# A change to a kernel

A Trainium2 kernel in raw Bass. Each change is traced through the code before it is run; then its result is given, and at the end why.

## The inputs

From the reference program:

~~~python
D_MODEL = 1024
BATCH = 1
SEQ = 512
DEPTH = 1
DEC_BATCH = 8
DEC_SEQ = 1
PAST_LEN = 4096
PAGE_SIZE = 128
D_MIX = D_MODEL
D_POOL = D_MIX // 4
D_CONV = D_MIX // 4
D_LRU = D_MIX // 2
D_IN = D_POOL + 2 * D_CONV + 2 * D_LRU
SPLITS = (D_POOL, D_POOL + D_CONV, D_POOL + 2 * D_CONV, D_POOL + 2 * D_CONV + D_LRU)
POOL_WINDOWS = (2, 4, 8, 16)
N_POOL_GROUPS = len(POOL_WINDOWS)
POOL_GROUP = D_POOL // N_POOL_GROUPS
POOL_BUF = max(POOL_WINDOWS) - 1
CONV_WIDTH = 31
CONV_BUF = CONV_WIDTH - 1
LRU_CONV_WIDTH = 4
LRU_BUF = LRU_CONV_WIDTH - 1
LRU_HEADS = 8
LRU_HEAD_DIM = D_LRU // LRU_HEADS
LRU_C = 8.0
N_EXPERTS = 32
TOP_K = 4
D_FF = D_MODEL
SWIGLU_ALPHA = 1.702
SWIGLU_LIMIT = 7.0
MOE_BLOCK = 128
RMS_EPS = 1e-6
LN_EPS = 1e-5
kernel_name = "hybrid_pool_conformer_rglru_moe_decoder_step"
~~~

The reference program's inputs, by name, type and shape:

~~~text
x_prompt: float32 [1, 512, 1024]
x_sample: float32 [8, 1, 1024]
state_pool: float32 [1, 8, 15, 256]
state_conv: float32 [1, 8, 30, 256]
state_lru_conv: float32 [1, 8, 3, 512]
state_lru_h: float32 [1, 8, 512]
c_prompt: float32 [1, 1024]
c_sample: float32 [8, 1024]
ada_w: float32 [1, 1024, 6144]
ada_b: float32 [1, 6144]
norm1_g: float32 [1, 1024]
w_in: float32 [1, 1024, 1792]
pool_w: float32 [1, 4, 64, 64]
pool_scale: float32 [1, 256]
conv_dw: float32 [1, 31, 256]
conv_b: float32 [1, 256]
conv_ln_g: float32 [1, 256]
conv_ln_b: float32 [1, 256]
lru_conv_w: float32 [1, 4, 512]
lru_conv_b: float32 [1, 512]
lru_wa: float32 [1, 8, 64, 64]
lru_ba: float32 [1, 512]
lru_wx: float32 [1, 8, 64, 64]
lru_bx: float32 [1, 512]
lru_lambda: float32 [1, 512]
w_out: float32 [1, 1024, 1024]
norm2_g: float32 [1, 1024]
router_w: float32 [1, 1024, 32]
router_b: float32 [1, 32]
moe_w_gate: float32 [1, 32, 1024, 1024]
moe_b_gate: float32 [1, 32, 1024]
moe_w_up: float32 [1, 32, 1024, 1024]
moe_b_up: float32 [1, 32, 1024]
moe_w_down: float32 [1, 32, 1024, 1024]
moe_b_down: float32 [1, 32, 1024]
final_g: float32 [1024]
~~~

## The kernel

This version passes the check below. Parts that the changes do not touch are left out, as marked.

~~~python
from contextlib import ExitStack
import concourse.bass as bass
# ... lines 3 to 8 stand in the diff
ACT = mybir.ActivationFunctionType
AX = mybir.AxisListType
P = 128
D = 1024
KC = D // P
SEQ, NB = 512, 8
TOK = SEQ + NB
TT = SEQ // P + 1
ROWS = [P] * (TT - 1) + [NB]
NC = NB + 1
D_POOL, D_CONV, D_LRU = 256, 256, 512
D_IN = D_POOL + 2 * D_CONV + 2 * D_LRU
PB, CB, LB = 15, 30, 3
CW, LW = 31, 4
E, K, DFF = 32, 4, 1024
BY_PE = (0, 2, 2, 3, 3)
XTRA = 24
MAIN = 24
COLS = MAIN + XTRA
CH = 2048
R_LO, R_HI = 8, 4
ADA_A = 8
WIN = D_IN // 256
ADA_B = 16
WOUT = 4
C_WIN, C_ADAB, C_WOUT = ADA_A, ADA_A + WIN, ADA_A + WIN + ADA_B
# ... lines 35 to 43 left out
WIDTH = [width_of(r) for r in ORDER]
BLOCKS = {2: (64,), 3: (64, 32), 4: (64, 64), 5: (64, 64, 32)}
# ... lines 46 to 61 left out
    flat = [(s - 1, t) for s in range(E + 1) for t in turns[s]]
    return [[(n,) + t for n, (c, t) in enumerate(flat) if c == s - 1] for s in range(E + 1)], [t for _, t in flat]
TURNS, GATHERS = plan_turns()
# ... lines 65 to 67 left out
    return sum(len(t) for t in TURNS[:s + 1])
# ... lines 69 to 74 stand in the diff
STACK_SLOTS = (5, 6, 7)
XW = SEQ + 28
RMS_EPS, LN_EPS = 1e-6, 1e-5
def trunk_program(nc, x_prompt, x_sample, state_pool, state_conv, state_lru_conv, state_lru_h, c_prompt, c_sample,
# ... lines 79 to 82 left out
    base = -(-nc.sbuf_base // 32) * 32
    top = nc.sbuf_usable_end
    def place(start, *items):
# ... lines 86 to 92 stand in the diff
        assert at <= top, (name, at, top)
        return out, at - base
    (w_lo, w_hi), _ = place(0, ("w_lo", [P, R_LO, CH], F32R), ("w_hi", [P, R_HI, CH], F32R))
# ... lines 96 to 107 stand in the diff
    (oT, oS, _), OEND = place(A0, ("oT", [P, TT - 1, 2, KC, P], F32R), ("oS", [P, KC, NB], F32), ("oS_pad", [P, KC, NB], F32))
    assert OEND <= W0
    (scr1,), _ = place(A0, ("scr1", [P, D], F32))
    (W,), Z0 = place(W0, ("W", [P, 10, TOK], F32))
    (x1,), _ = place(W0, ("x1", [P, TT, D], F32))
    PW = PB + SEQ
    (tail,), _ = place(W0, ("tail", [38, 3 * 512], F32))
# ... lines 115 to 125 left out
     head, win_s), B1 = place(
# ... lines 127 to 130 left out
    B2 = top - base - 4096 - 32
    B2 -= (base + B2) % 32
    (btab,), _ = place(B2, ("btab", [P, 2, 512], F32R))
    assert Z1 <= B0 and B1 <= B2, (Z1, B0, B1, B2)
    N0 = W0 + 6144
    (x2, g1b), XEND = place(X2_SLOTS[0] * CH * 4, ("x2", [P, TT, D], F32), ("g1b", [P, D], F32))
    (sh2b, A2b), YEND = place(X2_SLOTS[3] * CH * 4, ("sh2b", [P, D], F32), ("A2b", [P, D], F32))
    assert XEND <= (X2_SLOTS[2] + 1) * CH * 4 and YEND <= (X2_SLOTS[3] + 1) * CH * 4
# ... lines 139 to 162 stand in the diff
    (x2e, g2b, fgb, bdn, g2s, WT, diag), T0 = place(
        6 * CH * 4, ("x2e", [P, TT, D], F32), ("g2b", [P, D], F32), ("fgb", [P, D], F32), ("bdn", [E, D], F32),
        ("g2s", [NB, D], F32), ("WT", [E, TT, P], F32), ("diag", [P, TT, max(BY_PE), P], F32))
    (acc, out_t, sq_e), T1 = place(0, ("acc", [P, 2, D], F32), ("out_t", [P, TT, D], F32), ("sq_e", [P, D], F32))
    (yrow_a,), G1 = place(A0, ("yrow_a", [P, 2, K, D], F32))
    (_, yrow_b), G2 = place(N0, ("xrow_pad", [P, 2, D], F32), ("yrow_b", [P, 3, K, D], F32))
# ... lines 169 to 171 left out
# ... lines 172 to 179 stand in the diff
        bk = [psum[:, i, :] for i in range(8)]
# ... lines 181 to 184 left out
        def sem(name):
            return ctx.enter_context(nc.semaphore(name))
# ... lines 187 to 192 left out
        consts_done, pool_chain, dve_chain, act_chain = (
            sem("consts_done"), sem("pool_chain"), sem("dve_chain"), sem("act_chain"))
# ... lines 195 to 206 left out
        conv_done, tail_ps, pool_d_done, tail_out, old_rows = (
            sem("conv_done"), sem("tail_ps"), sem("pool_d_done"), sem("tail_out"), sem("old_rows"))
        mod_out, bc_loaded, rs_loaded = [sem("mod_out0"), sem("mod_out1")], sem("bc_loaded"), sem("rs_loaded")
        ada_sc, cvs_zero, stack_sp, stack_pl, conv_ps, conv_ev, wdiag_done = (
            sem("ada_sc"), sem("cvs_zero"), sem("stack_sp"), sem("stack_pl"), sem("conv_ps"), sem("conv_ev"), sem("wdiag_done"))
# ... lines 212 to 219 stand in the diff
        xt_ps, xg_a, xg_d, sel_done = sem("xt_ps"), sem("xg_a"), sem("xg_d"), sem("sel_done")
        glu_done, u_done, act_done, at_ps, aT_a = (
            sem("glu_done"), sem("u_done"), sem("act_done"), sem("at_ps"), sem("aT_a"))
        y_a, cur_done, cur_set, units_done = sem("y_a"), sem("cur_done"), sem("cur_set"), sem("units_done")
        y_out = [sem(f"y_out{i}") for i in range(5)]
        keys_done, ranks_ps, ids_ps = sem("keys_done"), sem("ranks_ps"), sem("ids_ps")
# ... lines 226 to 254 left out
# ... lines 255 to 261 stand in the diff
# ... lines 262 to 294 left out
        def _(sp):
# ... lines 296 to 356 left out
            def expert(s):
                if s < 2:
# ... lines 359 to 378 stand in the diff
# ... lines 379 to 381 left out
                before = e
            for c in range(4):
                fetch(first_chunk(E) + c, rows_of(moe_w_down, before, c))
            def extra(q):
                e = sp.value_load(task_i[0:1, bass.ds(q + E, 1)], min_val=0, max_val=E - 1)
# ... lines 387 to 397 stand in the diff
            sp.dma_start(fgb[:, :], final_g.rearrange("(a n) -> a n", a=1).to_broadcast([P, D])).then_inc(e_loaded, 16)
            sp.dma_start(bdn[:, :], moe_b_down[0]).then_inc(e_loaded, 16)
            sp.dma_start(g2s[:, :], mod_d[0:NB, 3 * D:4 * D]).then_inc(e_loaded, 16)
            for b in range(5):
# ... lines 402 to 408 stand in the diff
                dst = y_prompt[0].rearrange("(t p) d -> t p d", p=P)[t] if t < TT - 1 else \
                    y_sample.rearrange("b s d -> (b s) d")
                sp.dma_start(dst, out_t[0:ROWS[t], i, :]).then_inc(out_sent, 16)
            sp.wait_ge(out_sent, 16 * TT)
        @block.gpsimd
        def _(g):
            n_chain = [0]
            def link(ins):
                n_chain[0] += 1
                ins.then_inc(pool_chain, 1)
                g.wait_ge(pool_chain, n_chain[0])
# ... lines 420 to 451 left out
            link(g.affine_select(out=ident[:, :], in_=ident[:, :], compare_op=ALU.not_equal, fill=1.0, base=0,
                                 pattern=[[-1, P]], channel_multiplier=1))
            for r in range(4):
                link(g.tensor_copy(id4[32 * r:32 * r + 32, :], ident[32 * r:32 * r + 32, 32 * r:32 * r + 32]))
            link(g.affine_select(out=tri[:, :], in_=tri[:, :], compare_op=ALU.is_gt, fill=0.0, base=0,
# ... lines 457 to 466 stand in the diff
# ... lines 467 to 482 left out
            for t in range(TT):
                g.wait_ge(x2_done, 2 * t + 2)
                g.dma_start(x2_d[t * P:t * P + ROWS[t], :], x2[0:ROWS[t], t, :]).then_inc(x2_spill, 16)
# ... lines 486 to 492 stand in the diff
                    out=out, out_offset=None, in_=h2_d,
                    in_offset=bass.IndirectOffsetOnAxis(ap=index, axis=0),
                    bounds_check=h2_last, oob_is_err=False).then_inc(done, 16)
            def gather(n):
                col, rows, _ = GATHERS[n]
                rows_from(xrow[0:rows, n % 2, :], gidx[0:rows, col:col + 1], rows, x_rows[n % 2])
# ... lines 499 to 502 left out
            def scatter(s):
                unit = unit_of(ORDER[s])
                for b, w in enumerate(BLOCKS[WIDTH[s]]):
# ... lines 506 to 510 left out
# ... lines 511 to 520 stand in the diff
                for n, _, _, _ in TURNS[s + 1]:
                    g.wait_ge(xt_ps, n + 1)
# ... lines 523 to 531 left out
            def extra(q):
# ... lines 533 to 535 left out
                for b in range(2):
                    g.wait_ge(y_a, q * 2 + (ALL_BLOCKS + b + 1))
                    index(scur[b], sunit[:, bass.ds(q + MAIN, 1), b], b + 2, q)
# ... lines 539 to 544 stand in the diff
        def _(act):
            ac = nc.scalar
            n_chain = [0]
            def link(ins):
                n_chain[0] += 1
                ins.then_inc(act_chain, 1)
                act.wait_ge(act_chain, n_chain[0])
# ... lines 552 to 728 left out
            for dst, src in ((pool_p[0, 0], tail[0:15, 0:256]), (pool_s[0, :, PB - 1, :], tail[15:23, 0:256]),
# ... lines 730 to 732 left out
                act.dma_start(dst, src).then_inc(tail_out, 16)
            def sq2(t, n):
                r = ROWS[t]
                act.wait_ge(x2_done, 2 * t + n + 1)
                link(ac.activation(bk[1][0:r, :], x2[0:r, t, 512 * n:512 * n + 512], ACT.Square,
                                   accum_out=cols[0:r, SSQ2 + 2 * t + n:SSQ2 + 2 * t + n + 1]))
            for t in range(TT):
                r = ROWS[t]
# ... lines 741 to 743 left out
                link(ac.activation(cols[0:r, c2:c2 + 1], cols[0:r, c2:c2 + 1], ACT.Identity,
                                   bias=cols[0:r, c2 + 1:c2 + 2]))
# ... lines 746 to 752 stand in the diff
                ac.activation(h2T[:, :, 0:r], psum[:, 2:4, :].rearrange("p a (k r) -> p (a k) r", k=4)[:, :, 0:r],
                              ACT.Copy).then_inc(h2T_done, 1)
            act.wait_ge(exp_in, 1)
# ... lines 756 to 765 left out
            def y_rows(s):
                act.wait_ge(m_used, down_end(s + 1))
                for b, w in enumerate(BLOCKS[WIDTH[s]]):
# ... lines 769 to 771 left out
                    ac.activation(yst(n % Y_BUFS)[:, 0:8 * w], down_bank(s, b), ACT.Copy).then_inc(y_a, 1)
            def a_turned(blocks, before, q=None):
                for b, w in enumerate(blocks):
# ... lines 775 to 782 stand in the diff
# ... lines 783 to 801 left out
            def diagonals(i, t):
                r = ROWS[t]
                for j in range(BY_PE[i]):
                    ac.activation(diag[0:r, i, j, 0:r], ident[0:r, 0:r], ACT.Copy, scale=wts[0:r, t, j:j + 1])\
# ... lines 806 to 811 stand in the diff
                r = ROWS[t]
# ... lines 813 to 819 left out
        def _(dve):
# ... lines 821 to 826 left out
            def link(ins):
                dve.wait_ge(dve_chain, mark(ins))
# ... lines 829 to 1026 left out
            scale_rows(5)
# ... lines 1028 to 1033 stand in the diff
                r = ROWS[t]
# ... lines 1035 to 1042 left out
                for n in range(2):
# ... lines 1044 to 1046 left out
                    else:
                        for j in (2 * n, 2 * n + 1):
                            q4 = slice(256 * j, 256 * j + 256)
                            link(v.tensor_tensor(hf2[:, q4], bk[WO_BANK[0]][32 * j:32 * j + NB, 0:256], g1[0:r, q4],
# ... lines 1051 to 1056 stand in the diff
                link(v.scalar_tensor_tensor(hf2, x2[0:r, t, :], sd, A2[0:r, :], ALU.mult, ALU.mult))
                v.tensor_tensor(hf2, hf2, sh2[0:r, :], ALU.add).then_inc(h2_ready, 1)
                if t == 1:
                    dve.wait_ge(bias_loaded, 128)
                    link(v.tensor_scalar(bias_raw[:, 1, :], bias_raw[:, 1, :], 1.0, None, ALU.add))
# ... lines 1062 to 1095 stand in the diff
            link(v.scalar_tensor_tensor(lowa, rank, 16.0, tmp, ALU.add, ALU.add))
# ... lines 1097 to 1106 left out
            for b in range(1, 4):
# ... lines 1108 to 1116 stand in the diff
# ... lines 1117 to 1124 left out
            link(v.tensor_reduce(choice[:, :, :], hotr[:, :, :, :], AX.X, ALU.add))
# ... lines 1126 to 1147 stand in the diff
            link(v.reciprocal(total, total))
            link(v.tensor_tensor(wts[:, :, :], wts[:, :, :], total.to_broadcast([P, TT, K]), ALU.mult))
            for t in range(TT):
                w4 = tmpE4[:, :, :]
# ... lines 1152 to 1164 stand in the diff
                for a in range(2):
                    link(v.tensor_scalar(sunit[64 * h:64 * h + 64, :, a], idx_f[64 * a:64 * a + 64, :], 2.0, float(h),
                                         ALU.mult, ALU.add))
            for a in range(2):
                for q in range(4):
# ... lines 1170 to 1175 stand in the diff
# ... lines 1176 to 1183 left out
                                           ALU.min, ALU.mult).then_inc(act_done, 1)
# ... lines 1185 to 1193 stand in the diff
                    bias_rows(etab[:, ORDER[s + 1]:ORDER[s + 1] + 1])
# ... lines 1195 to 1197 left out
            def extra(q):
                dve.wait_ge(sel_done, q + E)
                bias_rows(etab[:, bass.ds(q + E, 1)])
# ... lines 1201 to 1206 stand in the diff
# ... lines 1207 to 1232 left out
        def _(pe):
# ... lines 1234 to 1453 left out
            def router(t):
                r = ROWS[t]
                pe.wait_ge(h2T_done, t + 1)
                if t == 0:
                    pe.wait_ge(rs_loaded, 80)
                for k in range(KC):
                    last = mm(bk[0][0:r, E * t:E * t + E], h2T[:, k, 0:r], rw[:, k, :], start=(k == 0),
                              stop=(k == KC - 1))
                last.then_inc(logit_ps, 1)
            project_out(0)
# ... lines 1464 to 1471 left out
# ... lines 1472 to 1496 stand in the diff
# ... lines 1497 to 1554 left out
            for s in range(E):
# ... lines 1556 to 1558 left out
                pe.wait_ge(xg_d, turns_before(s))
# ... lines 1560 to 1565 stand in the diff
                    pe.wait_ge(aT_a, before)
# ... lines 1567 to 1572 stand in the diff
                         c0 + 8, full_at(c0 + 8))
                pe.wait_ge(act_done, before + len(widths))
# ... lines 1575 to 1585 left out
            def extra(q):
# ... lines 1587 to 1601 left out
# ... lines 1602 to 1607 stand in the diff
# ... lines 1608 to 1655 left out
~~~

## The check

Each version is built for the chip and then run in the instruction-level simulator with its race detector on. The run must end, and the outputs must be finite and agree with the reference within bounds. A version can fail by a data race, a semaphore race, a deadlock, NaN or inf, wrong values, a read of memory that it has not written, or a refusal by the build. The simulator fills memory that was never written with NaN and refuses most reads of bytes that still belong to an earlier tile.

## Change 1, to the kernel above

~~~diff
--- before.py
+++ after.py
@@ -3,6 +3,7 @@
 from concourse import mybir
 F32 = mybir.dt.float32
 F32R = mybir.dt.float32r
+BF16 = mybir.dt.bfloat16
 I32 = mybir.dt.int32
 U32 = mybir.dt.uint32
 ALU = mybir.AluOpType
@@ -69,6 +70,10 @@
 ALL_BLOCKS, ALL_TURNS = blocks_before(E), turns_before(E)
 PRM_LOADS, BC_LOADS = 34, 3
 X2_SLOTS = (5, 6, 7, 1)
+EARLY, MIDDLE = 3, 15
+PLACE = (15, 16, 17, 0, 2, 3, 8, 9, 10, 11, 6, 7, 4, 1, 5, 12, 13, 14)
+CODES = TT * K
+FIRST = 96
 WIN_ORDER = [1, 2, 3, 5, 0, 4, 6]
 SLOT = ([0, 1, 2, 3, 4, 5, 6, 7] + [0, 1, 2, 3, 4, 0, 1] + [2, 3, 4, 5, 6, 7, 0, 1, 2, 3, 4, 5, 6, 7, 0, 1]
         + [2, 3, 4, 0])
@@ -86,7 +91,7 @@
         out, at = [], base + start
         for name, shape, dt in items:
             out.append(nc.alloc_sbuf_tensor_at(name, shape, dt, offset=at))
-            n = 4
+            n = 2 if dt is BF16 else 4
             for s in shape[1:]:
                 n *= s
             at += -(-n // 32) * 32
@@ -96,12 +101,14 @@
     (raw,), X0 = place(0, ("raw", [P, 12, CH], F32))
     (stack,), SEND = place(STACK_SLOTS[0] * CH * 4, ("stack", [P, 2, 4, XW], F32))
     assert SEND <= (STACK_SLOTS[-1] + 1) * CH * 4
-    (ident, id4, tri, ones, iota1, pmod, prmT, etab, iota0, ecol, krow0, kcol0, bsel, cols, task_i, cT, tokv, wts, wfull,
-     adab), XC = place(
+    (ident, id4, tri, ones, iota1, pmod, prmT, etab, iota0, ecol, krow0, kcol0, bsel, tri_b, ones_b,
+     iota1_b, codes, spots, prow, cols, task_i, cT, valid, wts, wfull, adab), XC = place(
         X0, ("ident", [P, P], F32), ("id4", [P, 32], F32), ("tri", [P, P], F32), ("ones", [P, P], F32), ("iota1", [P, P], F32),
         ("pmod", [P, P], F32), ("prmT", [P, 112], F32), ("etab", [P, E + XTRA], F32),
         ("iota0", [P, COLS], F32), ("ecol", [E, P], F32), ("krow0", [E, E], F32), ("kcol0", [E, 1], F32), ("bsel", [12, 12, NC], F32),
-        ("cols", [P, 64], F32), ("task_i", [1, 64], I32), ("cT", [P, KC, NC], F32), ("tokv", [P, TT, K], F32),
+        ("tri_b", [P, P], BF16), ("ones_b", [P, P], BF16), ("iota1_b", [P, P], BF16), ("codes", [P, TT, K], BF16),
+        ("spots", [P, TT, 2], BF16), ("prow", [P, 1], F32),
+        ("cols", [P, 64], F32), ("task_i", [1, 64], I32), ("cT", [P, KC, NC], F32), ("valid", [P, TT, K], F32),
         ("wts", [P, TT, K], F32), ("wfull", [P, TT, E], F32), ("adab", [P, 512], F32))
     A0 = XC
     (hT_hi, hT_lo), W0 = place(A0, ("hT_hi", [P, KC, TOK], F32R), ("hT_lo", [P, KC, TOK], F32R))
@@ -139,24 +146,29 @@
     (g1s, sh2s, A2s, h2f, rw, h2T, rbb, bias_raw), R0 = place(
         N0, ("g1s", [NB, D], F32), ("sh2s", [NB, D], F32), ("A2s", [NB, D], F32), ("h2f", [P, 2, D], F32),
         ("rw", [P, KC, E], F32), ("h2T", [P, KC, P], F32), ("rbb", [P, E], F32), ("bias_raw", [P, 2, 512], F32))
-    (logit, hot, hotr, mask, pp, rowm, tmpE4, v8, i8, i8f, smallE, choice, rows_i, task_n, task_f, slot1, slot_hot,
-     task_hot, xsel, xsel2, idx_f, krow, kcol, over, under, onehot, rankc), R1 = place(
-        A0, ("logit", [P, TT, E], F32), ("hot", [P, TT, K, E], F32), ("hotr", [P, TT, K, E], F32),
-        ("mask", [P, TT, E], F32), ("pp", [P, TT, E], F32), ("rowm", [P, TT, E], F32), ("tmpE4", [P, K, E], F32),
-        ("v8", [P, TT, 8], F32), ("i8", [P, TT, 8], U32), ("i8f", [P, TT, 8], F32), ("smallE", [P, 8, E], F32),
-        ("choice", [P, TT, K], F32), ("rows_i", [P, TT, K], I32), ("task_n", [P, TT, K], I32),
-        ("task_f", [P, TT, K], F32), ("slot1", [P, TT, K], F32), ("slot_hot", [P, TT * K, P], F32),
-        ("task_hot", [P, TT * K, COLS], F32), ("xsel", [P, XTRA, E], F32), ("xsel2", [P, XTRA, E], F32),
-        ("idx_f", [P, COLS], F32), ("krow", [E, E], F32), ("kcol", [E, 1], F32), ("over", [E, E], F32),
-        ("under", [E, E], F32), ("onehot", [E, E], F32), ("rankc", [E, 1], F32))
-    assert R0 <= B2 and R1 <= W0, (R0, R1, A0, B2, W0)
-    (glu, act_t, aT, xa, xb, yst_a), M0 = place(
-        A0, ("glu", [P, 3, 512], F32), ("act_t", [P, 3, 512], F32), ("aT", [P, 3, 4, P], F32), ("xa", [P, KC, P], F32),
-        ("xb", [P, KC, P], F32), ("yst_a", [P, 3, 512], F32))
+    TABLES = A0 + 16384
+    (hotr, pp, rowm, smallE, tmpE4, choice, rows_i, task_n, task_f, task1, slot1, slot_hot, task_hot, key_hot, idx_f, krow,
+     kcol, over, under, onehot, rankc), R1 = place(
+        TABLES, ("hotr", [P, TT, K, E], F32), ("pp", [P, TT, E], F32), ("rowm", [P, TT, E], F32),
+        ("smallE", [P, 8, E], F32), ("tmpE4", [P, K, E], F32), ("choice", [P, TT, K], F32), ("rows_i", [P, TT, K], I32),
+        ("task_n", [P, TT, K], I32), ("task_f", [P, TT, K], F32), ("task1", [P, TT, K], BF16), ("slot1", [P, TT, K], BF16),
+        ("slot_hot", [P, TT * K, P], BF16), ("task_hot", [P, TT * K, COLS], BF16),
+        ("key_hot", [P, TT * K, 2, COLS], BF16), ("idx_f", [P, COLS], F32), ("krow", [E, E], F32), ("kcol", [E, 1], F32),
+        ("over", [E, E], F32), ("under", [E, E], F32), ("onehot", [E, E], F32), ("rankc", [E, 1], F32))
+    (logit, hot, mask, v8, i8, i8f, slot01, hot01, found01, maskf), R2 = place(
+        R1, ("logit", [P, TT, E], F32), ("hot", [P, TT, K, E], BF16), ("mask", [P, TT, E], BF16), ("v8", [P, TT, 8], F32),
+        ("i8", [P, TT, 8], U32), ("i8f", [P, TT, 8], F32), ("slot01", [P, TT, 2], BF16),
+        ("hot01", [P, TT * 2, FIRST], BF16), ("found01", [P, 2], F32), ("maskf", [P, E], F32))
+    (xsel, xsel2), _ = place(TABLES + 5888, ("xsel", [P, XTRA, E], BF16), ("xsel2", [P, XTRA, E], BF16))
+    assert R0 <= B2 and R1 >= W0 and R2 <= N0, (R0, R1, R2, A0, B2, W0)
+    (glu, act_t, xb, xa, aT, yst_a), M0 = place(
+        A0, ("glu", [P, 3, 512], F32), ("act_t", [P, 3, 512], F32), ("xb", [P, KC, P], F32), ("xa", [P, KC, P], F32),
+        ("aT", [P, 3, 4, P], F32), ("yst_a", [P, 3, 512], F32))
+    assert TABLES >= A0 + 16384
     (xc, yst_b), M1 = place(W0, ("xc", [P, KC, 32], F32), ("yst_b", [P, 2, 512], F32))
-    (xrow, raw2, sel, gidx, sidx, sunit, qunit, gcur0, scur0, scur1), M2 = place(
+    (xrow, raw2, sel, gidx01, gidx, sidx, sunit, qunit, gcur0, scur0, scur1), M2 = place(
         N0, ("xrow", [P, 2, D], F32), ("raw2", [P, NBUF - 12, CH], F32), ("sel", [P, P], F32R),
-        ("gidx", [P, COLS], I32), ("sidx", [P, COLS], I32), ("sunit", [P, COLS, 2], I32), ("qunit", [P, 15, 2], I32), ("gcur0", [P, 1], I32),
+        ("gidx01", [P, 2], I32), ("gidx", [P, COLS], I32), ("sidx", [P, COLS], I32), ("sunit", [P, COLS, 2], I32), ("qunit", [P, 15, 2], I32), ("gcur0", [P, 1], I32),
         ("scur0", [P, 1], I32), ("scur1", [P, 1], I32))
     scur, xt = (scur0, scur1), (xa, xb, xc)
     assert M0 <= W0 and M1 <= N0 and M2 <= B2, (M0, W0, M1, N0, M2, B2)
@@ -172,8 +184,8 @@
     assert T0 <= 12 * CH * 4 and T1 <= 6 * CH * 4 and G1 <= W0
     mod_d = nc.dram_tensor("mod_scratch", (NC, 4 * D), F32).ap()
     x2_d = nc.dram_tensor("x2_scratch", (TT * P, D), F32).ap()
-    h2_d = nc.dram_tensor("h2_scratch", (TOK, D), F32).ap()
-    y_d = nc.dram_tensor("y_scratch", (TOK * K * 2, 512), F32).ap()
+    h2_d = nc.dram_tensor("h2_scratch", (P * TT, D), F32).ap()
+    y_d = nc.dram_tensor("y_scratch", (P * CODES * 2, 512), F32).ap()
     ctx = ExitStack()
     with ctx:
         psum = ctx.enter_context(nc.psum_tensor("psum", [P, 8, 512], F32))
@@ -212,8 +224,11 @@
         x2_loaded, wo_ps, x2_done, x2_spill = sem("x2_loaded"), sem("wo_ps"), sem("x2_done"), sem("x2_spill")
         sd2_done, h2_ready, h2_spill, h2T_ps, h2T_done, logit_ps = (
             sem("sd2_done"), sem("h2_ready"), [sem("h2_spill0"), sem("h2_spill1")], sem("h2T_ps"), sem("h2T_done"), sem("logit_ps"))
-        exp_in, exp_done, o_split, mu_ps, pp_done, slots_done, idx_ps, tables_done = (
-            sem("exp_in"), sem("exp_done"), sem("o_split"), sem("mu_ps"), sem("pp_done"), sem("slots_done"),
+        first_hot, first_ps, first_done, ids_done, all_tables = (
+            sem("first_hot"), sem("first_ps"), sem("first_done"), sem("ids_done"), sem("all_tables"))
+        mask_done, counts_ps = sem("mask_done"), sem("counts_ps")
+        exp_in, exp_done, o_split, mu_ps, pp_ps, slots_done, idx_ps, tables_done = (
+            sem("exp_in"), sem("exp_done"), sem("o_split"), sem("mu_ps"), sem("pp_ps"), sem("slots_done"),
             sem("idx_ps"), sem("tables_done"))
         tail_read = sem("tail_read")
         x_rows = [sem("x_rows0"), sem("x_rows1")]
@@ -255,7 +270,8 @@
         def slot_before(c):
             return max(b for b in range(c) if SLOT[b] == SLOT[c])
         def buf(n):
-            return raw[:, n, :] if n < 12 else raw2[:, n - 12, :]
+            at = PLACE[n]
+            return raw[:, at, :] if at < 12 else raw2[:, at - 12, :]
         def first_chunk(s):
             return 12 * s - 4 if s else 0
         def gate_end(s):
@@ -359,20 +375,26 @@
                     return s
                 return sp.value_load(task_i[0:1, ORDER[s]:ORDER[s] + 1], min_val=0, max_val=E - 1)
             def fetch(n, src):
-                if n < 12:
+                if n < EARLY:
+                    sp.wait_ge(mod_out[0], 256)
+                    sp.wait_ge(mod_out[1], 256)
+                elif n < MIDDLE:
                     sp.wait_ge(chunk_used, C_MOE)
-                    if n in X2_SLOTS:
+                    if PLACE[n] in X2_SLOTS:
                         sp.wait_ge(x2_spill, 16 * TT)
                         sp.wait_ge(h2_ready, TT)
                 elif n < NBUF:
-                    sp.wait_ge(tables_done, 1)
+                    sp.wait_ge(logit_ps, TT)
+                    sp.wait_ge(mask_done, 1)
+                    sp.wait_ge(h2_spill[0], 48)
+                    sp.wait_ge(h2_spill[1], 32)
                 else:
                     sp.wait_ge(m_used, n - NBUF + 1)
                 m_load(n % NBUF, src)
             before = None
             for s in range(E):
                 if s == 2:
-                    sp.wait_ge(tables_done, 1)
+                    sp.wait_ge(ids_done, 1)
                 e = expert(s)
                 for c in range(8):
                     fetch(first_chunk(s) + c, rows_of((moe_w_gate, moe_w_up)[c // 4], e, c % 4))
@@ -387,11 +409,10 @@
                 for c in range(12):
                     sp.wait_ge(m_used, q * 12 + (12 * E + c - 11))
                     m_load((12 + c) % NBUF, rows_of((moe_w_gate, moe_w_up, moe_w_down)[c // 4], e, c % 4))
+            sp.wait_ge(all_tables, 1)
             n = extras(sp, extra)
             sp.wait_ge(m_used, 372)
             sp.wait_ge(x2_spill, 16 * TT)
-            sp.wait_ge(mod_out[0], 256)
-            sp.wait_ge(mod_out[1], 256)
             for u in range(TT):
                 sp.dma_start(x2e[0:ROWS[u], u, :], x2_d[u * P:u * P + ROWS[u], :]).then_inc(e_loaded, 16)
             sp.dma_start(g2b[:, :], mod_d[NB:NC, 3 * D:4 * D].to_broadcast([P, D])).then_inc(e_loaded, 16)
@@ -402,7 +423,7 @@
                 sp.wait_ge(y_out[b], n * 16 + 16 * y_uses(b) if b in X_BUFS else 16 * y_uses(b))
             for i, t in enumerate(TAIL):
                 sp.dma_start(yrow[i][0:ROWS[t], :, :],
-                             y_d[t * P * K * 2:(t * P + ROWS[t]) * K * 2, :].rearrange("(p j h) d -> p j (h d)", j=K, h=2))\
+                             y_d.rearrange("(p t j h) d -> p t j (h d)", t=TT, j=K, h=2)[0:ROWS[t], t, :, :])\
                     .then_inc(fetched[i], 16)
             for i, t in enumerate(TAIL):
                 sp.wait_ge(out_ready, i + 1)
@@ -457,10 +478,20 @@
                                  pattern=[[1, P]], channel_multiplier=-1))
             link(g.affine_select(out=bsel[:, :, :], in_=bsel[:, :, :], compare_op=ALU.is_equal, fill=0.0, base=0,
                                  pattern=[[-1, 12], [0, NC]], channel_multiplier=1))
-            link(g.iota(tokv[:, :, :], pattern=[[P * K, TT], [1, K]], base=1, channel_multiplier=K,
+            link(g.memset(valid[:, :, :], 1.0))
+            link(g.affine_select(out=valid[:, TT - 1, :], in_=valid[:, TT - 1, :], compare_op=ALU.is_gt, fill=0.0,
+                                 base=NB, pattern=[[0, K]], channel_multiplier=-1))
+            link(g.iota(codes[:, :, :], pattern=[[K, TT], [1, K]], base=1, channel_multiplier=0,
                         allow_small_or_imprecise_dtypes=True))
-            g.affine_select(out=tokv[:, TT - 1, :], in_=tokv[:, TT - 1, :], compare_op=ALU.is_gt, fill=0.0,
-                            base=NB, pattern=[[0, K]], channel_multiplier=-1).then_inc(consts_done, 1)
+            link(g.iota(spots[:, :, 0], pattern=[[0, TT]], base=0, channel_multiplier=1,
+                        allow_small_or_imprecise_dtypes=True))
+            link(g.iota(spots[:, :, 1], pattern=[[1, TT]], base=1, channel_multiplier=0,
+                        allow_small_or_imprecise_dtypes=True))
+            link(g.iota(prow[:, :], pattern=[[0, 1]], base=0, channel_multiplier=1, allow_small_or_imprecise_dtypes=True))
+            link(g.iota(iota1_b[:, :], pattern=[[1, P]], base=1, channel_multiplier=0,
+                        allow_small_or_imprecise_dtypes=True))
+            link(g.memset(ones_b[:, :], 1.0))
+            g.tensor_copy(tri_b[:, :], tri[:, :]).then_inc(consts_done, 1)
             g.dma_start(pool_s[0, :, 0:PB - 1, :], state_pool[0, :, 1:PB, :]).then_inc(old_rows, 16)
             g.dma_start(conv_s[0, :, 0:CB - 1, :], state_conv[0, :, 1:CB, :]).then_inc(old_rows, 16)
             g.dma_start(lruc_s[0, :, 0:LB - 1, :], state_lru_conv[0, :, 1:LB, :]).then_inc(old_rows, 16)
@@ -486,7 +517,7 @@
             g.wait_ge(x2_spill, 16 * TT)
             g.wait_ge(h2_ready, TT)
             link(g.memset(xrow[:, :, :], 0.0))
-            h2_last, y_last, yq_last = g.to_reg(TOK - 1), g.to_reg(TOK * K * 2 - 1), g.to_reg(TOK * K * 4 - 1)
+            h2_last, y_last, yq_last = g.to_reg(P * TT - 1), g.to_reg(P * CODES * 2 - 1), g.to_reg(P * CODES * 4 - 1)
             y_q = y_d.rearrange("r (a c) -> (r a) c", a=2)
             def rows_from(out, index, count, done):
                 g.indirect_dma_start(
@@ -511,10 +542,13 @@
                     else:
                         rows_to(y_q, qunit[:, (unit + b) // 2, (unit + b) % 2:(unit + b) % 2 + 1], yq_last,
                                 yst(n % Y_BUFS)[:, 0:256], y_out[n % Y_BUFS])
+            g.wait_ge(h2_spill[0], 48)
+            g.wait_ge(h2_spill[1], 32)
+            g.wait_ge(first_done, 1)
+            for n in range(2):
+                rows_from(xrow[0:FIRST, n, :], gidx01[0:FIRST, n:n + 1], FIRST, x_rows[n])
+            g.wait_ge(xt_ps, 1)
             g.wait_ge(tables_done, 1)
-            gather(0)
-            gather(1)
-            g.wait_ge(xt_ps, 1)
             gather(2)
             g.wait_ge(units_done, 1)
             for s in range(E):
@@ -539,6 +573,7 @@
                     rows_to(y_d, scur[b][:, 0:1], y_last, yst(X_BUFS[b]), y_out[X_BUFS[b]])
             g.wait_ge(xt_ps, ALL_TURNS)
             g.wait_ge(x_rows[0], 16 * len(range(0, ALL_TURNS, 2)))
+            g.wait_ge(all_tables, 1)
             extras(g, extra)
             g.wait_ge(old_rows, 48)
         @block.scalar
@@ -746,7 +781,8 @@
                 ac.activation(cols[0:r, SD2 + t:SD2 + t + 1], cols[0:r, c2:c2 + 1], ACT.Sqrt, scale=1.0 / D,
                               bias=cols[0:r, EPS:EPS + 1]).then_inc(sd2_done, 1)
                 act.wait_ge(h2_ready, t + 1)
-                act.dma_start(h2_d[t * P:t * P + r, :], h2f[0:r, t % 2, :]).then_inc(h2_spill[t % 2], 16)
+                act.dma_start(h2_d.rearrange("(p t) d -> p t d", t=TT)[0:r, t, :], h2f[0:r, t % 2, :])\
+                    .then_inc(h2_spill[t % 2], 16)
                 act.wait_ge(h2T_ps, t + 1)
                 if t:
                     act.wait_ge(logit_ps, t)
@@ -775,8 +811,9 @@
                     act.wait_ge(at_ps, before + b + 1 if q is None else q * 2 + (before + b + 1))
                     ac.activation(aT[:, b, 0:w // 16, :].rearrange("p a b -> p (a b)"), bk[T_BANKS[b]][:, 0:8 * w], ACT.Copy)\
                         .then_inc(aT_a, 1)
-            act.wait_ge(tables_done, 1)
             x_low(xb, GATHERS[0][1], 1)
+            ac.activation(xb[:, 4:KC, 0:FIRST], bk[7].rearrange("p (k n) -> p k n", k=4)[:, :, 0:FIRST], ACT.Copy)\
+                .then_inc(xg_d, 1)
             for s in range(E):
                 gated(gate_end(s), [bank_of(G_BANKS, s, b) for b in range(len(BLOCKS[WIDTH[s]]))])
                 for n, _, rows, x in TURNS[s + 1]:
@@ -806,6 +843,7 @@
                         .then_inc(diag_done, 1)
             for i in range(TT - 1):
                 diagonals(i, TAIL[i])
+            act.wait_ge(all_tables, 1)
             extras(act, extra)
             diagonals(TT - 1, TAIL[TT - 1])
             for i, t in enumerate(TAIL):
@@ -1028,6 +1066,20 @@
             split_pool()
             for i in range(WOUT):
                 lo(C_WOUT + i)
+            def route(t):
+                r = ROWS[t]
+                dve.wait_ge(logit_ps, t + 1)
+                link(v.tensor_tensor(logit[0:r, t, :], bk[0][0:r, E * t:E * t + E], rbb[0:r, :], ALU.add))
+                link(v.max(v8[:, t, :], logit[:, t, :]))
+                link(v.max_index(i8[:, t, :], v8[:, t, :], logit[:, t, :]))
+                link(v.tensor_copy(i8f[:, t, :], i8[:, t, :]))
+                link(v.tensor_tensor(hot[:, t, :, :], iota0[:, 0:E].unsqueeze(1).to_broadcast([P, K, E]),
+                                     i8f[:, t, 0:K].unsqueeze(2).to_broadcast([P, K, E]), ALU.is_equal))
+                link(v.tensor_reduce(maskf[:, :], hot[:, t, :, :].rearrange("p j e -> p e j"), AX.X, ALU.add))
+                if t < TT - 1:
+                    link(v.tensor_copy(mask[:, t, :], maskf[:, :]))
+                else:
+                    v.tensor_scalar(mask[:, t, :], maskf[:, :], tri[:, NB:NB + 1], None, ALU.mult).then_inc(mask_done, 1)
             dve.wait_ge(x2_loaded, 32)
             dve.wait_ge(bc_loaded, 16 * BC_LOADS)
             for t in range(TT):
@@ -1051,6 +1103,8 @@
                                                  ALU.mult))
                     v.tensor_tensor(x2[0:r, t, q], x2[0:r, t, q], hf2[:, q], ALU.add).then_inc(x2_done, 1)
                 dve.wait_ge(x2_done, 2 * t + 2)
+                if t == TT - 1:
+                    route(2)
                 sd = cols[0:r, SD2 + t:SD2 + t + 1]
                 dve.wait_ge(sd2_done, t + 1)
                 link(v.reciprocal(sd, sd))
@@ -1062,34 +1116,45 @@
                     link(v.tensor_copy(btab[:, :, :], bias_raw[:, :, :]))
                     for q in (slice(E, 2 * E), slice(3 * E, 4 * E)):
                         link(v.tensor_tensor(btab[q, :, :], bias_raw[q, :, :], btab[q, :, :].bitcast(F32), ALU.subtract))
+                if t == 2:
+                    dve.wait_ge(tail_out, 128)
+                    link(v.memset(logit[:, :, :], 0.0))
+                    link(v.tensor_scalar(sel[:, :], pmod[:, :], 0.0, None, ALU.is_equal))
+                    route(0)
+                if t == 3:
+                    route(1)
             dve.wait_ge(h2_ready, TT)
-            link(v.memset(logit[:, :, :], 0.0))
-            dve.wait_ge(logit_ps, TT)
-            for t in range(TT):
-                r = ROWS[t]
-                link(v.tensor_tensor(logit[0:r, t, :], bk[0][0:r, E * t:E * t + E], rbb[0:r, :], ALU.add))
-            for t in range(TT):
-                link(v.max(v8[:, t, :], logit[:, t, :]))
-                link(v.max_index(i8[:, t, :], v8[:, t, :], logit[:, t, :]))
-            link(v.tensor_tensor(wts[:, :, :], v8[:, :, 0:K], v8[:, :, 0:1].to_broadcast([P, TT, K]), ALU.subtract))
-            v.tensor_copy(i8f[:, :, :], i8[:, :, :]).then_inc(exp_in, 1)
-            dve.wait_ge(exp_in, 1)
-            link(v.tensor_tensor(hot[:, :, :, :], iota0[:, 0:E].unsqueeze(1).unsqueeze(1).to_broadcast([P, TT, K, E]),
-                                 i8f[:, :, 0:K].unsqueeze(3).to_broadcast([P, TT, K, E]), ALU.is_equal))
-            link(v.tensor_reduce(mask[:, :, :], hot[:, :, :, :].rearrange("p t j e -> p t e j"), AX.X, ALU.add))
-            v.tensor_scalar(mask[:, TT - 1, :], mask[:, TT - 1, :], tri[:, NB:NB + 1], None, ALU.mult)\
-                .then_inc(pp_done, 1)
+            route(3)
+            route(4)
+            v.sem_inc(sel_done, 1)
+            dve.wait_ge(pp_ps, 1)
+            before = bk[5][:, 0:TT * E].rearrange("p (t e) -> p t e", t=TT)
+            link(v.scalar_tensor_tensor(slot01[:, :, :], before[:, :, 0:2], 1.0, mask[:, :, 0:2], ALU.add, ALU.mult))
+            v.tensor_tensor(hot01[:, :, :], iota1_b[:, 0:FIRST].unsqueeze(1).to_broadcast([P, TT * 2, FIRST]),
+                            slot01[:, :, :].rearrange("p t e -> p (t e)").unsqueeze(2).to_broadcast([P, TT * 2, FIRST]),
+                            ALU.is_equal).then_inc(first_hot, 1)
             cnt, xe, base_, lowa, higha, cap, tmp, over_ = (smallE[:, i, :] for i in range(8))
-            dve.wait_ge(pp_done, 2)
-            link(v.tensor_copy(cnt, bk[5][:, TT * E:TT * E + E]))
-            link(v.scalar_tensor_tensor(kcol[:, :], bk[5][0:E, 256:257], 32.0, kcol0[:, :], ALU.mult, ALU.add))
+            dve.wait_ge(counts_ps, 1)
+            link(v.tensor_copy(cnt, bk[7][:, 0:E]))
+            link(v.scalar_tensor_tensor(kcol[:, :], bk[7][0:E, 256:257], 32.0, kcol0[:, :], ALU.mult, ALU.add))
             link(v.scalar_tensor_tensor(krow[:, :], cnt[0:E, :], 32.0, krow0[:, :], ALU.mult, ALU.add))
             v.tensor_scalar(over[:, :], krow[:, :], kcol[:, 0:1], None, ALU.is_lt).then_inc(keys_done, 1)
+            dve.wait_ge(first_ps, 1)
+            place01 = bk[1][0:FIRST, 0:4].rearrange("p (e a) -> p e a", a=2)
+            link(v.tensor_scalar(found01[0:FIRST, :], place01[:, :, 1], 0.0, 16384.0, ALU.is_equal, ALU.mult))
+            link(v.scalar_tensor_tensor(found01[0:FIRST, :], place01[:, :, 1], -1.0, found01[0:FIRST, :], ALU.add, ALU.add))
+            link(v.scalar_tensor_tensor(found01[0:FIRST, :], place01[:, :, 0], float(TT), found01[0:FIRST, :],
+                                        ALU.mult, ALU.add))
+            v.tensor_copy(gidx01[0:FIRST, :], found01[0:FIRST, :]).then_inc(first_done, 1)
             link(v.tensor_scalar(under[:, :], krow[:, :], kcol[:, 0:1], None, ALU.is_gt))
             link(v.tensor_reduce(rankc[:, :], under[:, :], AX.X, ALU.add))
             v.tensor_scalar(onehot[:, :], iota0[0:E, 0:E], rankc[:, 0:1], None, ALU.is_equal).then_inc(keys_done, 1)
-            link(v.scalar_tensor_tensor(pp[:, :, :], bk[5][:, 0:TT * E].rearrange("p (t e) -> p t e", t=TT), 1.0,
-                                        mask[:, :, :], ALU.add, ALU.mult))
+            v.tensor_tensor(wts[:, :, :], v8[:, :, 0:K], v8[:, :, 0:1].to_broadcast([P, TT, K]), ALU.subtract)\
+                .then_inc(exp_in, 1)
+            link(v.scalar_tensor_tensor(pp[:, :, :], before, 1.0, mask[:, :, :], ALU.add, ALU.mult))
+            dve.wait_ge(ids_ps, 1)
+            link(v.tensor_copy(etab[:, 0:E], bk[2][:, 0:E]))
+            v.tensor_copy(task_i[:, 0:E], etab[0:1, 0:E]).then_inc(ids_done, 1)
             dve.wait_ge(ranks_ps, 1)
             rank = bk[4][:, 0:E]
             link(v.tensor_scalar(tmp, rank, -12.0, 0.0, ALU.add, ALU.min))
@@ -1108,9 +1173,6 @@
                 link(v.scalar_tensor_tensor(xe, over_, float(P * b), xe, ALU.is_gt, ALU.add))
             link(v.tensor_tensor_scan(base_, ones[:, 0:E], xe, 0.0, ALU.mult, ALU.add))
             link(v.tensor_copy(task_i[:, N_AT:N_AT + 1], base_[0:1, E - 1:E]))
-            bx = lambda x: x.unsqueeze(1).to_broadcast([P, XTRA, E])
-            iq = iota1[:, 0:XTRA].unsqueeze(2).to_broadcast([P, XTRA, E])
-            link(v.tensor_tensor(xsel2[:, :, :], bx(base_), iq, ALU.is_ge))
             link(v.tensor_tensor(base_, base_, xe, ALU.subtract))
             link(v.tensor_scalar(higha, base_, float(P), float(MAIN * P), ALU.mult, ALU.add))
             link(v.tensor_tensor(higha, higha, lowa, ALU.subtract))
@@ -1126,22 +1188,17 @@
             link(v.tensor_copy(rows_i[:, :, :], choice[:, :, :]))
             link(v.tensor_scalar(task_n[:, :, :], rows_i[:, :, :], 7, None, ALU.arith_shift_right))
             link(v.tensor_copy(task_f[:, :, :], task_n[:, :, :]))
-            link(v.scalar_tensor_tensor(slot1[:, :, :], task_f[:, :, :], float(-P), choice[:, :, :], ALU.mult, ALU.add))
-            link(v.tensor_scalar(slot1[:, :, :], slot1[:, :, :], 1.0, None, ALU.add))
+            link(v.scalar_tensor_tensor(choice[:, :, :], task_f[:, :, :], float(-P), choice[:, :, :], ALU.mult, ALU.add))
+            link(v.tensor_scalar(slot1[:, :, :], choice[:, :, :], 1.0, None, ALU.add))
+            link(v.scalar_tensor_tensor(task1[:, :, :], task_f[:, :, :], 1.0, valid[:, :, :], ALU.add, ALU.mult))
             flat = lambda x: x[:, :, :].rearrange("p t j -> p (t j)").unsqueeze(2)
-            link(v.tensor_tensor(slot_hot[:, :, :], iota1[:, :].unsqueeze(1).to_broadcast([P, TT * K, P]),
+            link(v.tensor_tensor(task_hot[:, :, :], iota1_b[:, 0:COLS].unsqueeze(1).to_broadcast([P, TT * K, COLS]),
+                                 flat(task1).to_broadcast([P, TT * K, COLS]), ALU.is_equal))
+            link(v.tensor_tensor(slot_hot[:, :, :], iota1_b[:, :].unsqueeze(1).to_broadcast([P, TT * K, P]),
                                  flat(slot1).to_broadcast([P, TT * K, P]), ALU.is_equal))
-            link(v.tensor_tensor(task_hot[:, :, :], iota0[:, :].unsqueeze(1).to_broadcast([P, TT * K, COLS]),
-                                 flat(task_f).to_broadcast([P, TT * K, COLS]), ALU.is_equal))
-            v.tensor_tensor(task_hot[:, :, :], task_hot[:, :, :],
-                            flat(tokv).to_broadcast([P, TT * K, COLS]), ALU.mult).then_inc(slots_done, 1)
-            link(v.tensor_tensor(xsel[:, :, :], bx(base_), iq, ALU.is_lt))
-            link(v.tensor_tensor(xsel[:, :, :], xsel[:, :, :], xsel2[:, :, :], ALU.mult))
-            link(v.tensor_tensor(xsel[:, :, :], xsel[:, :, :], bx(iota0[:, 0:E]), ALU.mult))
-            link(v.tensor_reduce(etab[:, E:E + XTRA], xsel[:, :, :], AX.X, ALU.add))
-            dve.wait_ge(ids_ps, 1)
-            link(v.tensor_copy(etab[:, 0:E], bk[6][:, 0:E]))
-            link(v.tensor_copy(task_i[:, 0:E + XTRA], etab[0:1, :]))
+            link(v.tensor_tensor(key_hot[:, :, 0, :], task_hot[:, :, :], flat(codes).to_broadcast([P, TT * K, COLS]),
+                                 ALU.mult))
+            v.tensor_scalar(key_hot[:, :, 1, :], task_hot[:, :, :], prow[:, 0:1], None, ALU.mult).then_inc(slots_done, 1)
             dve.wait_ge(exp_done, 1)
             total = choice[:, :, 0:1]
             link(v.tensor_reduce(total.rearrange("p t a -> p (t a)"), wts[:, :, :], AX.X, ALU.add))
@@ -1152,13 +1209,11 @@
                 link(v.tensor_tensor(w4, hot[:, t, :, :], wts[:, t, :].unsqueeze(2).to_broadcast([P, K, E]), ALU.mult))
                 link(v.tensor_reduce(wfull[:, t, :], w4.rearrange("p j e -> p e j"), AX.X, ALU.add))
             dve.wait_ge(idx_ps, 1)
-            found = bk[3][:, 0:COLS]
+            found, found_p = bk[3][:, 0:COLS], bk[3][:, COLS:2 * COLS]
             link(v.tensor_scalar(idx_f[:, :], found, 0.0, 16384.0, ALU.is_equal, ALU.mult))
             link(v.scalar_tensor_tensor(idx_f[:, :], found, -1.0, idx_f[:, :], ALU.add, ALU.add))
+            link(v.scalar_tensor_tensor(idx_f[:, :], found_p, float(CODES), idx_f[:, :], ALU.mult, ALU.add))
             link(v.tensor_copy(sidx[:, :], idx_f[:, :]))
-            dve.wait_ge(x2_spill, 16 * TT)
-            dve.wait_ge(h2_spill[0], 48)
-            dve.wait_ge(h2_spill[1], 32)
             v.tensor_scalar(gidx[:, :], sidx[:, :], 2, None, ALU.arith_shift_right).then_inc(tables_done, 1)
             dve.wait_ge(tables_done, 1)
             for h in range(2):
@@ -1170,6 +1225,15 @@
                     link(v.tensor_scalar(qunit[32 * q:32 * q + 32, :, a], idx_f[64 * a:64 * a + 32, 0:15], 4.0, float(q),
                                          ALU.mult, ALU.add))
             v.sem_inc(units_done, 1)
+            link(v.tensor_tensor(tmp, base_, xe, ALU.add))
+            bx = lambda x: x.unsqueeze(1).to_broadcast([P, XTRA, E])
+            iq = iota1[:, 0:XTRA].unsqueeze(2).to_broadcast([P, XTRA, E])
+            link(v.tensor_tensor(xsel2[:, :, :], bx(tmp), iq, ALU.is_ge))
+            link(v.tensor_tensor(xsel[:, :, :], bx(base_), iq, ALU.is_lt))
+            link(v.tensor_tensor(xsel[:, :, :], xsel[:, :, :], xsel2[:, :, :], ALU.mult))
+            link(v.tensor_tensor(xsel[:, :, :], xsel[:, :, :], bx(iota0[:, 0:E]), ALU.mult))
+            link(v.tensor_reduce(etab[:, E:E + XTRA], xsel[:, :, :], AX.X, ALU.add))
+            v.tensor_copy(task_i[:, E:E + XTRA], etab[0:1, E:E + XTRA]).then_inc(all_tables, 1)
             def bias_rows(col):
                 v.tensor_tensor(sel[:, :], pmod[:, :], col.to_broadcast([P, P]), ALU.is_equal).then_inc(sel_done, 1)
             def clipped(end, banks):
@@ -1185,9 +1249,6 @@
             def x_high(x, rows, count):
                 dve.wait_ge(xt_ps, count)
                 v.tensor_copy(x[:, 4:KC, 0:rows], bk[7].rearrange("p (k n) -> p k n", k=4)[:, :, 0:rows]).then_inc(xg_d, 1)
-            dve.wait_ge(tail_out, 128)
-            bias_rows(etab[:, 0:1])
-            x_high(xb, GATHERS[0][1], 1)
             for s in range(E):
                 clipped(up_end(s), [bank_of(U_BANKS, s, b) for b in range(len(BLOCKS[WIDTH[s]]))])
                 if s < E - 1:
@@ -1201,6 +1262,7 @@
                 x_high(xa, P, q + (ALL_TURNS + 1))
                 clipped(q * 12 + (12 * E + 8), (bk[0], bk[1]))
                 activate((64, 64), ALL_BLOCKS, q)
+            dve.wait_ge(all_tables, 1)
             extras(dve, extra)
             dve.wait_ge(e_loaded, 16 * (TT + 4))
             def combine(i, t):
@@ -1472,25 +1534,33 @@
             router(TT - 2)
             turn_h(TT - 1)
             router(TT - 1)
-            pe.wait_ge(pp_done, 1)
-            for t in range(TT):
-                for b in range(t):
-                    mm(bk[5][:, E * t:E * t + E], ones[:, :], mask[:, b, :], start=(b == 0), stop=False)
-                mm(bk[5][:, E * t:E * t + E], tri[:, :], mask[:, t, :], start=(t == 0), stop=True)
+            pe.wait_ge(mask_done, 1)
+            mm(bk[5][:, 0:TT * E], tri_b[:, :], mask[:, :, :].rearrange("p t e -> p (t e)"), start=True, stop=False)
+            for b in range(1, TT):
+                last = mm(bk[5][:, E * b:TT * E], ones_b[:, :], mask[:, 0:TT - b, :].rearrange("p t e -> p (t e)"),
+                          start=False, stop=(b == TT - 1))
+            last.then_inc(pp_ps, 1)
             for b in range(TT):
-                last = mm(bk[5][:, E * TT:E * TT + E], ones[:, :], mask[:, b, :], start=(b == 0), stop=(b == TT - 1))
+                mm(bk[7][:, 0:E], ones_b[:, :], mask[:, b, :], start=(b == 0), stop=(b == TT - 1))
             for b in range(TT):
-                last = mm(bk[5][0:E, 256:256 + E], mask[:, b, :], ones[:, 0:E], start=(b == 0), stop=(b == TT - 1))
-            last.then_inc(pp_done, 1)
+                last = mm(bk[7][0:E, 256:256 + E], mask[:, b, :], ones_b[:, 0:E], start=(b == 0), stop=(b == TT - 1))
+            last.then_inc(counts_ps, 1)
+            pe.wait_ge(first_hot, 1)
+            for e in range(2):
+                for t in range(TT):
+                    last = mm(bk[1][0:FIRST, 2 * e:2 * e + 2], hot01[:, 2 * t + e, :], spots[:, t, :], start=(t == 0),
+                              stop=(t == TT - 1))
+            last.then_inc(first_ps, 1)
             pe.wait_ge(keys_done, 1)
             mm(bk[4][:, 0:E], ones[0:E, :], over[:, :], start=True, stop=True).then_inc(ranks_ps, 1)
             pe.wait_ge(keys_done, 2)
-            mm(bk[6][:, 0:E], ecol[:, :], onehot[:, :], start=True, stop=True).then_inc(ids_ps, 1)
-            pe.wait_ge(slots_done, 1)
-            for i in range(TT * K):
-                last = mm(bk[3][:, 0:COLS], slot_hot[:, i, :], task_hot[:, i, :], start=(i == 0),
-                          stop=(i == TT * K - 1))
-            last.then_inc(idx_ps, 1)
+            mm(bk[2][:, 0:E], ecol[:, :], onehot[:, :], start=True, stop=True).then_inc(ids_ps, 1)
+            def find_rows():
+                pe.wait_ge(slots_done, 1)
+                for i in range(TT * K):
+                    last = mm(bk[3][:, 0:2 * COLS], slot_hot[:, i, :], key_hot[:, i, :, :].rearrange("p a c -> p (a c)"),
+                              start=(i == 0), stop=(i == TT * K - 1))
+                last.then_inc(idx_ps, 1)
             def turn_rows(b, rows, full, evicted, count):
                 pe.wait_ge(x_rows[b], full)
                 if evicted is not None:
@@ -1560,6 +1630,8 @@
                 if s >= 3:
                     pe.wait_ge(y_a, blocks_before(s - 2))
                 project(0, [bank_of(G_BANKS, s, b) for b in range(len(widths))], widths, parts_of(s), c0, full_at(c0))
+                if s == 0:
+                    find_rows()
                 if s >= 2:
                     pe.wait_ge(y_a, blocks_before(s - 1))
                 if s:
@@ -1567,6 +1639,8 @@
                 project(1, [bank_of(U_BANKS, s, b) for b in range(len(widths))], widths, parts_of(s), c0 + 4, full_at(c0 + 4))
                 for n, _, rows, _ in TURNS[s + 1]:
                     turn_rows(n % 2, rows, 16 * (n // 2 + 1), before if before else None, n)
+                if s == 1:
+                    pe.wait_ge(tables_done, 1)
                 if s:
                     pe.wait_ge(glu_done, before + len(widths))
                     down([down_bank(s - 1, b) for b in range(len(BLOCKS[WIDTH[s - 1]]))], BLOCKS[WIDTH[s - 1]],
@@ -1602,6 +1676,7 @@
                 pe.wait_ge(aT_a, q * 2 + (ALL_BLOCKS + 2))
                 down((bk[2], bk[3]), (64, 64), 20, full(8))
             pe.wait_ge(WT_done, 1)
+            pe.wait_ge(all_tables, 1)
             extras(pe, extra)
             def tail_out_banks(i):
                 return [bk[2 * (i % 4) + n][0:ROWS[TAIL[i]], :] for n in range(2)]
~~~

### Trace

1. Inventory in diff order.
- `BF16` is added, with `PLACE`, `EARLY`, `MIDDLE`, `CODES` = 20 and `FIRST` = 96; `place` counts 2 bytes for BF16.
- Constants gain `tri_b`, `ones_b`, `iota1_b`, `codes`, `spots`, `prow`; `valid` replaces `tokv`.
- Router tables move to `TABLES` = A0+16384 and to R1. `xsel` overlays `slot_hot`, `xb` now sits before `xa`, and `gidx01` is new.
- `h2_d` and `y_d` take p-major rows.
- New semaphores: `first_hot`, `first_ps`, `first_done`, `ids_done`, `all_tables`, `mask_done`, `counts_ps`, `pp_ps`.
- SP: `fetch` waits change. Pool: the first two gathers use `gidx01`. ACT: it writes both halves of turn 0.
- DVE: `route(t)` reads `bk[0]` inside the token loop, and the order of tables changes.
- PE: bf16 counting, counts in `bk[7]`, ids in `bk[2]`, first rows in `bk[1]`, `find_rows` in `bk[3]` after the first gate projection.

2. Table bytes from `TABLES`. `hotr` takes 2560, `pp` and `rowm` 1280 (3840), `smallE` 1024 (4864), `tmpE4` 512 (5376), four padded small tables 384 (5760), `task1` and `slot1` 128 (5888). So `xsel` at +5888 begins exactly at `slot_hot`. Then `slot_hot` 5120, `task_hot` 1920, `key_hot` 3840, `idx_f` 192, and 576 for the rest: 17536. With W0 = A0+33280, R1 = W0+640. The second group takes 640+1280+320+480+32+1920+32+128 = 4832, so R2 = W0+5472, under N0 = W0+6144. The asserts on R1 and R2 hold.

3. Total space. Constants grow by 896 bytes and `gidx01` adds 32. From the printed shapes A0 = 107552, N0 = 146976, and M2 = 146976+8192+49152+512+32+192+192+384+128+96 = 205856. With 208 KiB usable and a small base, B2 is near 208864. M2 fits with about 3000 bytes left. B0 and B1 are left out.

4. Is bf16 exact enough? `codes` reach 20, `spots` 127, `prow` 127, `slot1` 128, `task1` 48: all at most 256. `slot01` may exceed 256 and round, but a rounded value cannot fall to 96 or less. Sums go to fp32 PSUM, and reductions write F32 (`maskf`, `etab`). No fault in values.

5. Index arithmetic. Found code c = 4t+j+1, then c-1+20p gives p·20+4t+j, and a shift right by 2 gives 5p+t, the row of `h2_d.rearrange("(p t) d -> p t d", t=TT)`. The first gather computes 5p+(t+1)-1. An absent row gets 16384-1, outside `bounds_check` P*TT-1 = 639. The tail view `(p t j h)` agrees.

6. Does the new matmul prefix count correctly? Block t receives `tri_b`·mask[t], plus `ones_b`·mask[t-b] for b = 1..t. Its first write is the full-width start, the later ones add. For t = 4 that is masks 3, 2, 1, 0. Correct.

7. n = 15..17 go to raw2[0..2], N0+8192..N0+32768, over `A2s`, `h2f`, `rw`, `h2T`, `rbb`, `bias_raw`. Spill counts 48 and 32 close `h2f`, `logit_ps` TT closes `rw` and `h2T`, and `mask_done` closes `rbb`. n = 0..2 go to N0+32768..N0+57344, above R0 = N0+29824. Older B0 tenants there are not printed; only the `mod_out` waits are visible.

8. ACT no longer waits `tables_done`. Can `xa` destroy tables? Turn 1 follows `find_rows`, hence `slots_done`. If it targets `xa`, ACT's low half covers `TABLES`..+2048, inside `hotr`, already read. The high half reaches `xe` at +3968, but DVE writes it, after `all_tables` in its own stream. `aT` and `yst_a` depend on `act_done`, later still. These overlays are ordered.

9. ACT increments `xg_d` for turn 0 and DVE for later turns. PE needs `xg_d` 1 before it proceeds to turn 1, so the DVE increment cannot meet the first wait. `bk[7]` counts are read before `keys_done` 1, which PE awaits before turn 0. Both close.

10. `tail` spans W0..W0+6144 under the new `logit` and `hot`. `dve.wait_ge(tail_out, 128)` precedes the memset at t == 2, and every `route` follows it.

11. Could `route` wait for ever? `route(2)` at t = 4 wants `logit_ps` 3, which needs `h2T_done` 3 and `h2_ready` 3, already given by DVE. Nothing printed closes a cycle.

12. What does `route` share with PE while both run? The removed code waited `logit_ps` TT before any DVE read of `bk[0]`. Now `route(2)` waits `logit_ps` 3 and reads `bk[0][0:128, 64:96]`. PE's `router(3)` writes `bk[0][0:128, 96:128]`, the same bank and quadrants. Its printed waits are only `h2T_done` 4; ACT gives that after `h2_ready` 4, `h2T_ps` 4 and `logit_ps` 3. DVE gave `h2_ready` 4 in iteration t = 3, before `route(2)`. So `router(3)` may start while `route(2)` reads.

13. Does anything order them the other way? `route(2)` follows `x2_done` 10 but does not wait `logit_ps` 4. `router(3)` precedes `turn_h(TT-1)`, so the later `h2_ready` 5 does not hold it. The same shape holds for `route(0)` against `router(1)`, and `route(1)` against `router(2)`, subject to the left-out PE loop. The PSUM page of the Trainium skill says a TensorE write and a VectorE read in one bank and quadrant collide even at disjoint columns. No printed line separates them. `route(3)` against `router(4)` is safe, since `h2_ready` 5 precedes `route(3)` and nothing else orders it: this needs correcting.

14. Correction to step 13: `h2_ready` 5 before `route(3)` enables `router(4)` rather than delaying it, and `route(3)` waits only `logit_ps` 4. `router(4)` writes `bk[0][0:8, 128:160]` while `route(3)` reads partitions 0..127 of `bk[0]`. This pair is also unordered. Only `route(4)`, at `logit_ps` 5, is safe.

15. Other banks: `before` in `bk[5]` is apart from counts in `bk[7]`; `bk[1]` is read before `first_done`; `bk[3]` is guarded at s == 1 by `tables_done`. Whether the first gate banks avoid `bk[4]`, still read as `rank`, rests on the left-out `G_BANKS`.

16. Weighing. Layout, indices and the overlays examined hold on the printed lines. The strongest open fault is DVE reading `bk[0]` in `route(2)` and `route(3)` while `router(3)` and `router(4)` may write that bank. It would be reported as a PSUM bank conflict, before any output is compared. The doubt is whether the detector judges by bank or by bytes, since the columns are disjoint, or whether a left-out PE wait orders them. The forecast is a data race.

Verdict before the run: it fails with a data race (chance of passing: 45 in 100).

### Result

The version failed with a data race.

~~~text
PsumBankConflict: PSUM bank conflict (core 0): PE WRITE(psum) and the earlier DVE READ(psum) both use PSUM bank 0, partitions 0-31, and nothing orders them: the earlier instruction is DVE instruction #237 and engine PE is only synchronized with DVE instructions through #223.
Prior Instruction I-4049 : DVE TensorTensor wait:S[logit_ps]>=1 out=[dt.float32@logit_155_set:[[160, 128], [1, 32]]] in=[dt.float32@psum_set:[[4096, 128], [1, 32]], dt.float32@rbb_132_set:[[32, 128], [1, 32]]] op=AluOpType.add  update:S[dve_chain]++1
Current Instruction I-6457 :  PE Matmult wait:S[h2T_done]>=2 out=[dt.float32@psum_set+32:[[4096, 128], [1, 32]]] in=[dt.float32@rw_130_set:[[256, 128], [1, 32]], dt.float32@h2T_131_set:[[1024, 128], [1, 128]]] start_tensor_calc=True stop_tensor_calc=False tile_size=(128, 128) tile_position=(0, 0) 
~~~

## Trying a fix

Step 13 found it: `route(0)` against `router(1)`. I-4049, DVE #237, reads `bk[0]` after `logit_ps` 1. I-6457 writes columns from 32 after `h2T_done` 2, with PE synchronized only through #223. Each later `router(t)` must await `route(t - 1)`'s read, including step 14's last pair.

~~~diff
--- before.py
+++ after.py
@@ -227,5 +227,5 @@
         first_hot, first_ps, first_done, ids_done, all_tables = (
             sem("first_hot"), sem("first_ps"), sem("first_done"), sem("ids_done"), sem("all_tables"))
-        mask_done, counts_ps = sem("mask_done"), sem("counts_ps")
+        mask_done, counts_ps, logit_read = sem("mask_done"), sem("counts_ps"), sem("logit_read")
         exp_in, exp_done, o_split, mu_ps, pp_ps, slots_done, idx_ps, tables_done = (
             sem("exp_in"), sem("exp_done"), sem("o_split"), sem("mu_ps"), sem("pp_ps"), sem("slots_done"),
@@ -1070,5 +1070,7 @@
                 r = ROWS[t]
                 dve.wait_ge(logit_ps, t + 1)
-                link(v.tensor_tensor(logit[0:r, t, :], bk[0][0:r, E * t:E * t + E], rbb[0:r, :], ALU.add))
+                v.tensor_tensor(logit[0:r, t, :], bk[0][0:r, E * t:E * t + E], rbb[0:r, :], ALU.add)\
+                    .then_inc(logit_read, 1)
+                dve.wait_ge(logit_read, t + 1)
                 link(v.max(v8[:, t, :], logit[:, t, :]))
                 link(v.max_index(i8[:, t, :], v8[:, t, :], logit[:, t, :]))
@@ -1517,4 +1519,6 @@
                 r = ROWS[t]
                 pe.wait_ge(h2T_done, t + 1)
+                if t:
+                    pe.wait_ge(logit_read, t)
                 if t == 0:
                     pe.wait_ge(rs_loaded, 80)
~~~

Routes run in order 0 to 4, so `logit_read` t means that `route(t - 1)` has read its bank, while `logit_ps` orders the other direction. The risk is a cycle: `route(t - 1)` can need `project_out(t + 1)`, which likely precedes `router(t)` in the left-out PE loop. One semaphore is added. A later conflict, such as the first gate projection against `rank` in `bk[4]`, could have been hidden. A pass is somewhat more likely. Chance of passing: 68 in 100.

The patched version passed the check.

The pass confirms that the added order removes the reported conflict without a deadlock, and it showed no conflict over `rank` in `bk[4]`; the patched version was not run on a chip. The patch cures the fault: `router(t)` waits in PE until `route(t - 1)` has read. It keeps the early routes, but `router(1)` now waits for a read that DVE reaches only in iteration t == 2. The place of `project_out(t + 1)` was a guess at left-out lines.

## Why change 1 failed

Two engines need an order between their accesses to one PSUM bank and quadrant, even where the columns are disjoint. In the kernel before the change, `dve.wait_ge(logit_ps, TT)` kept every DVE read of the logits after all five writes, and the change removed it.

A chip would be harmed whenever the accesses overlap in time: the PSUM page of the Trainium skill says that a TensorE write and a VectorE read there raise `PSUM_COLLISION`, and that the read may return wrong data. This kernel was not run on a chip.

The trace in hindsight. The forecast was right. Step 12 decided it, with the missing order between a `bk[0]` read and the next router's write. Step 13 named the reported pair, but as "the same shape"; step 16 put `route(2)` and `route(3)` foremost, while the run met the earlier pair first.

Step 13 was false in "`route(3)` against `router(4)` is safe"; step 14 corrected it, since `route(3)` waits only `logit_ps` 4.

The message settles step 16's doubts: bank and partitions decide, not bytes, and no left-out PE wait orders the reported pair. The further pairs of steps 13 and 14 are likely faults that the run did not name; the patched version orders them with the same wait. Step 15 left `G_BANKS` open; the passing run reported no conflict there.

To carry over. When a consumer's wait for all writes is split into per-tile waits, check each early read against every later write by the producer, on another engine, to the same PSUM bank and quadrant, even where the columns are disjoint.
